# A change to a kernel

A Trainium2 kernel in Tile. Each change is traced through the code before it is run; then its result is given, and at the end why.

## The inputs

From the reference program:

~~~python
D_MODEL = 1024
BATCH = 1
SEQ = 512
DEPTH = 1
MIX_WIDTH = D_MODEL
DIFF_WIDTH = MIX_WIDTH // 2
GMLP_WIDTH = MIX_WIDTH - DIFF_WIDTH
DIFF_HEADS = 4
DIFF_HEAD_DIM = DIFF_WIDTH // (2 * DIFF_HEADS)
QK_WIDTH = DIFF_HEADS * DIFF_HEAD_DIM
GMLP_GROUPS = 8
GMLP_GROUP_DIM = GMLP_WIDTH // GMLP_GROUPS
CHUNK = 128
Q_BLOCK = 128
IN_WIDTH = 4 * QK_WIDTH + DIFF_WIDTH + 2 * GMLP_WIDTH
N_EXPERTS = 32
TOP_K = 4
D_FF = D_MODEL
SWIGLU_LIMIT = 7.0
SWIGLU_ALPHA = 1.702
EXPERT_BLOCK = 128
LN_EPS = 1e-5
DEEPNORM_ALPHA = (2.0 * DEPTH) ** 0.25
DEEPNORM_BETA = (8.0 * DEPTH) ** -0.25
kernel_name = "hybrid_diffattn_gmlp_moe_deepnorm"
_first_inputs = setup_inputs
_narrow_inputs = setup_inputs
~~~

The reference program's inputs, by name, type and shape:

~~~text
x: float32 [1, 512, 1024]
w_in: float32 [1, 1024, 2560]
lambda_q1: float32 [1, 64]
lambda_k1: float32 [1, 64]
lambda_q2: float32 [1, 64]
lambda_k2: float32 [1, 64]
subln_g: float32 [1, 128]
gmlp_ln_g: float32 [1, 512]
gmlp_ln_b: float32 [1, 512]
w_spatial: float32 [1, 8, 128, 128]
b_spatial: float32 [1, 8, 128]
w_o: float32 [1, 1024, 1024]
ln1_g: float32 [1, 1024]
ln1_b: float32 [1, 1024]
w_router: float32 [1, 1024, 32]
b_router: float32 [1, 32]
w_up: float32 [1, 32, 1024, 2048]
b_up: float32 [1, 32, 2048]
w_down: float32 [1, 32, 1024, 1024]
b_down: float32 [1, 32, 1024]
ln2_g: float32 [1, 1024]
ln2_b: float32 [1, 1024]
~~~

## The kernel

This version passes the check below. Parts that the changes do not touch are left out, as marked.

~~~python
import math
from contextlib import ExitStack
import concourse.bass as bass
from concourse import mybir
from concourse._compat import with_exitstack
from concourse.masks import make_identity
F32 = mybir.dt.float32
# ... lines 8 to 13 stand in the diff
PSUM = bass.MemoryType.PSUM
S = 512
D = 1024
NT = 4
KT = 8
NE = 32
ALPHA = 2.0 ** 0.25
EPS = 1e-5
# ... lines 22 to 27 left out
RAW_BUFS = 6
RING_N = 5
# ... lines 30 to 32 left out
RSQRT_SEED = float(0x5F3759DF - (1 << 22) + (1 << 30))
# ... lines 34 to 44 left out
        for _ in range(max(2, (len(stacked) + len(mid)) // k // 2)):
# ... lines 46 to 49 left out
def moe_layer(ctx, tc, x, w_in, lambda_q1, lambda_k1, lambda_q2, lambda_k2, subln_g, gmlp_ln_g,
# ... lines 51 to 54 left out
    psp = ctx.enter_context(tc.tile_pool(name="ps", bufs=1, space=PSUM))
    PG = psp.tile([128, 1024], F32, name="PG")
    PL = psp.tile([128, 1024], F32, name="PL")
    PD = psp.tile([128, 1024], F32, name="PD")
    X0 = psp.tile([128, 512], F32, name="X0")
    X1 = psp.tile([128, 512], F32, name="X1")
    xb = [X0, X1]
    count = {}
    def nxt(kind, n):
        count[kind] = count.get(kind, -1) + 1
        return count[kind] % n
    def xbank():
# ... lines 67 to 74 stand in the diff
            n *= v
        a = t[0:p, off:off + n]
        if len(shape) == 2:
            a = a.rearrange("p (a b) -> p a b", a=shape[0])
# ... lines 79 to 85 stand in the diff
    small = [0]
    def sm(*shape, p=128, dt=F32):
        n = 1
        for v in shape:
            n *= v
        o = small[0]
        small[0] += n
        assert small[0] <= SMALL_WORDS, small
        a = view(SM, o, *shape, p=p)
        return a if dt is F32 else a.bitcast(dt)
# ... lines 96 to 121 stand in the diff
    def load_part(g, j, parts):
        if g not in wraw:
            wraw[g] = view(raw_tile(), 0, 8, 512)
        n = 8 // parts
        nc.sync.dma_start(wraw[g][:, j * n:(j + 1) * n], win_v[:, j * n:(j + 1) * n, COL[g]:COL[g] + 512])
    def load_group(g, parts=2):
        for j in range(parts):
            load_part(g, j, parts)
    nc.sync.dma_start(xs[:, 0], x2[0:128])
    load_part("v", 0, 4)
    for i in range(1, NT):
# ... lines 133 to 140 stand in the diff
    ones = view(t_const, 128, 128)
    nc.gpsimd.memset(ones, 1.0)
    maskneg = view(t_const, 0, 128)
# ... lines 144 to 149 stand in the diff
    tri_str = view(t_const, 384, 128)
    nc.gpsimd.affine_select(out=tri_str, in_=ones, pattern=[[1, 128]], base=0,
                            channel_multiplier=-1, compare_op=OP.is_gt, fill=0.0)
    iota = words("iota", 128)
# ... lines 154 to 156 left out
    pcol = sm(1)
    nc.gpsimd.iota(pcol, pattern=[[0, 1]], base=0, channel_multiplier=1,
                   allow_small_or_imprecise_dtypes=True)
    xTh = view(BC, 0, 8, 512)
    xTl = view(BC, 4096, 8, 512)
    xs_v = xs.rearrange("p i (q k) -> p i q k", k=8)
    half_banks = [PD[:, 0:512], PD[:, 512:1024], X0, X1]
    for i in range(NT):
        ts_ = slice(i * 128, (i + 1) * 128)
        for hf in range(2):
            pt = half_banks[(2 * i + hf) % 4].rearrange("p (k t) -> p k t", k=4)
            for k in range(4):
# ... lines 169 to 186 stand in the diff
            for i in range(NT):
                ts_ = slice(i * 128, (i + 1) * 128)
                for kk in range(2):
                    kt = 2 * j + kk
                    nc.tensor.matmul(banks[i], xTh[:, kt, ts_], wh[:, kk], start=(kt == 0), stop=False)
                    nc.tensor.matmul(banks[i], xTh[:, kt, ts_], wl[:, kk], start=False, stop=False)
# ... lines 193 to 227 stand in the diff
    nc.vector.tensor_tensor(lprod[:, 1], lamv[:, 2], lamv[:, 3], op=OP.mult)
    nc.vector.tensor_reduce(lsum, lprod, axis=AX.X, op=OP.add)
    nc.scalar.activation(lsum, lsum, AF.Exp)
    nc.vector.scalar_tensor_tensor(nlam, lsum[:, 1:2], LAMBDA_INIT, lsum[:, 0:1],
# ... lines 232 to 377 stand in the diff
        if s == 0:
            return slice(FIXED_EXPERT, FIXED_EXPERT + 1)
        return bass.ds(nc.sync.value_load(eid[0:1, s:s + 1], min_val=0, max_val=NE - 1), 1)
    wu_l = w_up[0].rearrange("e (p k) f -> e p k f", p=128)
# ... lines 382 to 384 left out
    def load_up(e, part, heavy):
        raw = raw_tile()
        if heavy:
            dst = raw.rearrange("p (k g f) -> p k g f", k=8, g=2)
            for g in range(2):
                nc.sync.dma_start(dst[:, :, g], wu_h[e, :, :, g, part].rearrange("o p k f -> (o p) k f"))
        else:
            dst = raw.rearrange("p (k f) -> p k f", k=2)
            nc.sync.dma_start(dst, wu_l[e, :, part * 2:part * 2 + 2].rearrange("o p k f -> (o p) k f"))
        return raw
    def load_down(e, part, heavy):
        raw = raw_tile()
        if heavy:
            src = wd_h[e, :, :, part]
            dst = raw.rearrange("p (k f) -> p k f", k=8)
        else:
            src = wd_l[e, :, part * 4:part * 4 + 4]
# ... lines 402 to 409 stand in the diff
    st1 = sm(2, 6)
    mv1 = sm(2)
    nv1, rs1, t1 = sm(1), sm(1), sm(1)
    lg = view(t_r, 384, 2, 32)
    mx8 = sm(4, 8)
    ix8 = view(t_r, 448, 4, 8).bitcast(U32)
    nmx = sm(4)
    gs4 = sm(4)
    g4 = view(t_r, 480, 4, 4)
    idf = view(t_r, 496, 4, 4)
    t_k2 = words("k2", 1024)
# ... lines 421 to 424 left out
    G = view(t_r, 256, 4, 32)
    xrs = []
    for i in range(2):
        xrs.append(view(W, i * 1024, 1024))
# ... lines 429 to 444 stand in the diff
            nc.vector.bn_stats(st_[:, c], tv[:, c])
        nc.vector.bn_aggr(mv_, st_)
        nc.vector.tensor_scalar(nv_, mv_[:, 1:2], EPS, -0.5, op0=OP.add, op1=OP.mult)
        rsqrt(rs_, nv_, t_)
        nc.vector.scalar_tensor_tensor(t, t, mv_[:, 0:1], g, op0=OP.subtract, op1=OP.mult)
        nc.vector.scalar_tensor_tensor(t, t, rs_, b, op0=OP.mult, op1=OP.add)
    x1v = x1.rearrange("p i (q k) -> p i q k", k=8)
    def ln1_route(i, P):
        xr = xrs[i % 2]
        if i >= 2:
            nc.sync.dma_start(xr, x2[i * 128:(i + 1) * 128])
# ... lines 456 to 462 stand in the diff
                nc.tensor.transpose(tp[:, k], x1v[:, i, :, hf * 4 + k], ident)
            (nc.scalar.copy if hf == 0 else nc.vector.tensor_copy)(x1T[:, hf * 4:hf * 4 + 4], tp)
        lp = xbank()[:, 0:32]
        for k in range(KT):
            nc.tensor.matmul(lp, x1T[:, k], wr[:, k], start=(k == 0), stop=(k == 7))
        lgi = lg[:, i % 2]
        nc.vector.tensor_tensor(lgi, lp, brb, op=OP.add)
# ... lines 470 to 500 left out
    nc.vector.tensor_tensor(bmask[:, 0:3], bge[:, 0:3], bge[:, 1:4], op=OP.subtract)
    nc.vector.tensor_copy(bmask[:, 3:4], bge[:, 3:4])
    nc.vector.tensor_reduce(ecol, bge[:, 1:4], axis=AX.X, op=OP.add)
    nc.vector.scalar_tensor_tensor(ecol, ecol, -32.0, pcol, op0=OP.mult, op1=OP.add)
    for (dst, src) in ((ccol, ecol), (crow, e32)):
        nc.vector.tensor_scalar(dst, src, float(FIXED_EXPERT), 1e6, op0=OP.is_equal, op1=OP.mult)
        nc.vector.tensor_tensor(dst, dst, src, op=OP.subtract)
    cj = sm(1)
    ncj = sm(1)
    nc.vector.tensor_scalar_add(cj, pcol, float(S))
# ... lines 511 to 517 stand in the diff
        prev = P
    ln1_route(NT - 1, prev)
    for part in range(2, 4):
        raw_of[(0, "u", part)] = load_up(slot_expert(0), part, False)
    t_rt = raw_tile()
    rtn = [0]
    def rt(*shape, p=128):
        n = 1
        for v in shape:
# ... lines 527 to 534 left out
        rows = slice(b * 32, (b + 1) * 32)
# ... lines 536 to 543 left out
    def list_cols(lp, rows, dst=None):
# ... lines 545 to 590 left out
    nc.vector.tensor_reduce(rank, cmp_, axis=AX.X, op=OP.add)
# ... lines 592 to 617 left out
    tb = tokc.unsqueeze(2).to_broadcast([128, 4, 32])
# ... lines 619 to 622 left out
    nc.vector.scalar_tensor_tensor(R[:, :, :, 3], gsv, 1.0 / SWIGLU, R[:, :, :, 2].bitcast(F32),
                                   op0=OP.mult, op1=OP.subtract)
    onehot = words("p64", 32, F32R)
    nc.vector.tensor_copy(onehot, P4)
    heavy = [r for r in range(1, NE) if capacity(r) > 128]
    onehot_h = words("p64h", 2 * len(heavy), F32R).rearrange("p (g s) -> p g s", g=2)
# ... lines 629 to 635 stand in the diff
    nc.vector.tensor_scalar_add(braw[64:128], braw[64:128], 1.0)
    bup = words("bup", 1024, F32R)
    nc.scalar.copy(bup, braw)
    for b in (1, 3):
        rows = slice(b * 32, (b + 1) * 32)
        nc.vector.tensor_tensor(bup[rows], braw[rows], bup[rows].bitcast(F32), op=OP.subtract)
    oh = view(words("oh", 512, F32R), 0, 4, 128)
    t_xy = words("k2", 1024)
    ys.append(t_xy)
    def list_mask(s, blk, rows):
        for i in range(NT):
# ... lines 647 to 653 left out
    def transpose_half(dst, src, hf, rows):
        sv = src.rearrange("p (q k) -> p q k", k=8)
        tp = xbank()[:, 0:4 * rows].rearrange("p (k t) -> p k t", k=4)
# ... lines 657 to 673 left out
    class Slot:
        def __init__(self, s):
            self.s = s
            self.nblk = (capacity(s) + 127) // 128
            self.rows = capacity(s) // self.nblk
            self.stacked = self.rows <= 64
            self.down_psum = PD
            assert not self.stacked or self.rows == 64
            self.lists, self.xg, self.xT, self.aT, self.y = [], [], [], [], []
        def mask(self, b):
            list_mask(self.s, b, self.rows)
        def fetch(self, b):
            idx, gt, _ = list_rows(self.s, self.rows)
# ... lines 687 to 692 left out
        def t_a(self, b, hf):
            if hf == 0:
                self.aT.append(t_buf(self.rows))
            transpose_half(self.aT[b], act2[b][0:self.rows], hf, self.rows)
        def bias(self, P, gl, c0, start=True):
            ks = slice(gl * 64, gl * 64 + 64)
            nc.tensor.matmul(P, onehot[ks, self.s:self.s + 1].to_broadcast([64, self.rows]), bup[ks, c0:c0 + 512],
                             start=start, stop=False)
        def bias_h(self, P, gl, q):
            v = onehot_h[:, gl, self.s - heavy[0]:self.s - heavy[0] + 1].to_broadcast([128, self.rows])
            nc.tensor.matmul(P[:, gl * 256:gl * 256 + 256], v, bup[:, q * 256:q * 256 + 256], start=False, stop=False)
        def stacked_mm(self, P, T, k, hi, lo, first, last):
            both = T[:, k]
            for c in range(2):
# ... lines 707 to 721 stand in the diff
            def mm(*hl):
                for n, P in enumerate(Ps):
                    for c in range(2):
                        cs = slice(c * 512, (c + 1) * 512)
                        nc.tensor.matmul(P[0:64, cs], low_ident[64:128], hl[n][64:128, cs], start=False, stop=True)
            return copies, mm
        def act(self, q):
            if self.nblk == 1:
                r_ = slice(0, self.rows)
                return act2[0][r_], PG[r_], PL[r_]
            P = (PG, PL)[q % 2].rearrange("p (b n) -> p b n", b=2)
# ... lines 733 to 740 left out
        def out_a(self, hf):
# ... lines 742 to 744 left out
            else:
                if hf == 0:
                    self.y = [y_buf(), y_buf()]
                P = (PD, PL)[hf].rearrange("p (b n) -> p b n", b=2)
                for b in range(2):
                    nc.scalar.activation(self.y[b][:, hf * 512:hf * 512 + 512], P[:, b], AF.Copy,
                                         scale=self.lists[b][1])
# ... lines 752 to 754 left out
        def up_chunks(self):
            out_ = []
            if self.stacked:
                for kt in range(KT):
                    for gl in range(2):
                        def mm(hi, lo, kt=kt, gl=gl):
                            P = (PG, PL)[gl]
# ... lines 762 to 765 left out
                        def src(t, kt=kt, gl=gl):
# ... lines 767 to 769 left out
            elif self.nblk == 1:
                for kt in range(KT):
                    for gl in range(2):
                        P = (PG, PL)[gl][0:self.rows]
# ... lines 774 to 867 left out
    for hf in range(2):
# ... lines 869 to 872 left out
        P = (PD, PG, PL, PD)[i]
# ... lines 874 to 893 left out
    for (_, c0), (r1, c1) in zip(CAP_STEPS, CAP_STEPS[1:]):
# ... lines 895 to 899 left out
    nc.vector.tensor_reduce(nbc, gts, axis=AX.X, op=OP.add)
# ... lines 901 to 932 left out
    L = RING_N
# ... lines 934 to 936 left out
    def at(c, f, lead=L):
# ... lines 938 to 946 left out
        last = {}
# ... lines 948 to 963 left out
    for n, sl in enumerate(slots):
        nb = sl.nblk
        c0 = where[(n - 2, "u", 8 if nb == 1 else 2)] if n >= 2 else 0
# ... lines 967 to 987 left out
        for hf in range(nb):
# ... lines 989 to 994 left out
    def emit_splits(c, upto):
        while emitted[0] < min(upto, len(stream)):
            key, (part, src, shape, _), last = stream[emitted[0]]
            if key is None:
                if part > c:
                    return
                ready[emitted[0]] = src()
            else:
                ready[emitted[0]] = split_ring(src(raw_of[key + (part,)]), *shape)
            emitted[0] += 1
            if last:
# ... lines 1006 to 1011 stand in the diff
            emit_splits(c, c + 1)
            stream[c][1][3](*ready.pop(c))
            emit_splits(c + 1, limit(c + 1))
            for _, f in events.pop(c, []):
                f()
        for c in sorted(events):
            for _, f in events[c]:
                f()
    itm = sm(9)
# ... lines 1021 to 1029 left out
    with tc.For_i(0, trips, 1) as it:
# ... lines 1031 to 1053 left out
        def transposed(dst, src):
            sv = src.rearrange("p (q k) -> p q k", k=8)
            for hf in range(2):
                tp = xb[hf].rearrange("p (k t) -> p k t", k=4)
# ... lines 1058 to 1061 left out
        for c in range(4):
            P = (PG, PL)[c // 2][:, (c % 2) * 512:(c % 2) * 512 + 512]
# ... lines 1064 to 1070 left out
        nc.scalar.activation(sg, g, AF.Sigmoid, scale=SWIGLU)
# ... lines 1072 to 1080 left out
        nc.scalar.activation(y, PD, AF.Copy, scale=gt)
# ... lines 1082 to 1096 left out
def kernel(**inputs):
# ... lines 1098 to 1104 left out
    for name in _INS:
        a = _np.ascontiguousarray(inputs[name])
        arrays[f"in_{name}_dram"] = a
        args.append(nc.dram_tensor(f"in_{name}_dram", a.shape, _mybir.dt.from_np(a.dtype), kind="ExternalInput").ap())
    for i, (shape, dtype) in enumerate(_OUTS):
        dt = _mybir.dt.from_np(_np.dtype(dtype))
        args.append(nc.dram_tensor(f"out_{i}_dram", shape, dt, kind="ExternalOutput").ap())
# ... lines 1112 to 1116 left out
~~~

## The check

Each version is built for the chip and then run in the instruction-level simulator with its race detector on. The run must end, and the outputs must be finite and agree with the reference within bounds. A version can fail by a data race, a semaphore race, a deadlock, NaN or inf, wrong values, a read of memory that it has not written, or a refusal by the build. The simulator fills memory that was never written with NaN and refuses most reads of bytes that still belong to an earlier tile. Tile gives a tile its slot at its first write; tiles of one tag take their slots in the order in which the code first writes them, while other ready work may be reordered; a deadlock over slots is found when the kernel is built.

## Change 1, to the kernel above

~~~diff
--- before.py
+++ after.py
@@ -8,6 +8,7 @@
 F32R = mybir.dt.float32r
 I32 = mybir.dt.int32
 U32 = mybir.dt.uint32
+BF16 = mybir.dt.bfloat16
 AF = mybir.ActivationFunctionType
 OP = mybir.AluOpType
 AX = mybir.AxisListType
@@ -67,8 +68,9 @@
         return xb[nxt("x", 2)]
     def words(tag, n, dt=F32, bufs=1):
         return pool.tile([128, n], dt, tag=tag, bufs=bufs, name=f"{tag}_{nxt('tile', 1 << 30)}")
-    def raw_tile(dt=F32):
-        return words("raw", 4096, dt, bufs=RAW_BUFS)
+    def raw_tile(dt=F32, at=None):
+        j = nxt("raw", RAW_BUFS) if at is None else at
+        return words(f"raw{j}", 4096, dt)
     def view(t, off, *shape, p=128):
         n = 1
         for v in shape:
@@ -79,7 +81,7 @@
         elif len(shape) == 3:
             a = a.rearrange("p (a b c) -> p a b c", a=shape[0], b=shape[1])
         return a
-    ring = words("ring", RING_N * 2048, F32R)
+    ring = [words(f"ring{j}", 2048, F32R) for j in range(RING_N)]
     BC = words("bc", 8192, F32R)
     W = words("w", 6144)
     SM = words("small", SMALL_WORDS)
@@ -96,26 +98,36 @@
     def split_to(hi, lo, src, eng=nc.vector):
         nc.scalar.copy(hi, src)
         eng.tensor_tensor(lo, src, hi.bitcast(F32), op=OP.subtract)
+    ring_n = [3]
+    def ring_next():
+        return ring[nxt("ring", ring_n[0])]
+    def ring_new(j, dt=F32R):
+        ring[j] = words(f"ring{j}", 2048, dt)
+        return ring[j]
     def split_ring(src, *shape, eng=nc.vector):
-        o = nxt("ring", RING_N) * 2048
-        hi = view(ring, o, *shape)
-        lo = view(ring, o + 1024, *shape)
+        e = ring_next()
+        hi = view(e, 0, *shape)
+        lo = view(e, 1024, *shape)
         split_to(hi, lo, src, eng)
         return hi, lo
-    def rsqrt(y, nvh, t):
+    def rsqrt_steps(y, nvh, t):
         one = nvh.shape[-1] == 1
-        nc.vector.tensor_single_scalar(t.bitcast(I32), nvh.bitcast(I32), 1, op=OP.logical_shift_right)
-        nc.vector.tensor_scalar(y.bitcast(I32), t.bitcast(I32), -1.0, RSQRT_SEED, op0=OP.mult, op1=OP.add)
+        steps = [lambda: nc.vector.tensor_single_scalar(t.bitcast(I32), nvh.bitcast(I32), 1, op=OP.logical_shift_right),
+                 lambda: nc.vector.tensor_scalar(y.bitcast(I32), t.bitcast(I32), -1.0, RSQRT_SEED, op0=OP.mult,
+                                                 op1=OP.add)]
         for _ in range(3):
             if one:
-                nc.vector.scalar_tensor_tensor(t, y, nvh, y, op0=OP.mult, op1=OP.mult)
+                steps.append(lambda: nc.vector.scalar_tensor_tensor(t, y, nvh, y, op0=OP.mult, op1=OP.mult))
             else:
-                nc.vector.tensor_tensor(t, y, y, op=OP.mult)
-                nc.vector.tensor_tensor(t, t, nvh, op=OP.mult)
-            nc.vector.scalar_tensor_tensor(y, t, 1.5, y, op0=OP.add, op1=OP.mult)
+                steps.append(lambda: nc.vector.tensor_tensor(t, y, y, op=OP.mult))
+                steps.append(lambda: nc.vector.tensor_tensor(t, t, nvh, op=OP.mult))
+            steps.append(lambda: nc.vector.scalar_tensor_tensor(y, t, 1.5, y, op0=OP.add, op1=OP.mult))
+        return steps
+    def rsqrt(y, nvh, t):
+        for f in rsqrt_steps(y, nvh, t):
+            f()
     x2 = x[0]
     xs = view(raw_tile(), 0, 4, 1024)
-    t_hh = raw_tile()
     win_v = w_in[0].rearrange("(p k) f -> p k f", p=128)
     COL = {"q": 0, "k": 512, "v": 1024, "gu": 1536, "gv": 2048}
     wraw = {}
@@ -133,8 +145,27 @@
         nc.sync.dma_start(xs[:, i], x2[i * 128:(i + 1) * 128])
     for j in range(1, 4):
         load_part("v", j, 4)
+    load_group("gv")
+    gln = view(words("k2", 1024), 0, 2, 512)
+    nc.sync.dma_start(gln[:, 0], gmlp_ln_g.partition_broadcast(128))
+    nc.sync.dma_start(gln[:, 1], gmlp_ln_b.partition_broadcast(128))
+    t_lam = words("bup", 1024)
+    lamv = view(t_lam, 0, 4, 64)
+    for n, v in enumerate((lambda_q1, lambda_k1, lambda_q2, lambda_k2)):
+        nc.sync.dma_start(lamv[:, n], v.partition_broadcast(128))
+    gcol = sm(1)
+    nc.sync.dma_start(gcol, subln_g.rearrange("o e -> e o"))
+    bsp = sm(8)
+    nc.sync.dma_start(bsp, b_spatial[0].rearrange("g t -> t g"))
+    wsraw = view(W, 2048, 8, 128)
+    nc.sync.dma_start(wsraw, w_spatial[0].rearrange("g t s -> t g s"))
     load_group("q")
     load_group("k")
+    t_r = words("r", 512)
+    wr = view(t_r, 0, 8, 32)
+    nc.sync.dma_start(wr, w_router[0].rearrange("(p k) e -> p k e", p=128))
+    brb = sm(32)
+    nc.sync.dma_start(brb, b_router.partition_broadcast(128))
     ident = words("ident", 128)
     make_identity(nc, ident)
     t_const = words("oh", 512)
@@ -144,6 +175,10 @@
     nc.gpsimd.memset(maskneg, 0.0)
     nc.gpsimd.affine_select(out=maskneg, in_=maskneg, pattern=[[-1, 128]], base=0,
                             channel_multiplier=1, compare_op=OP.is_ge, fill=-1e30)
+    ident_b = words("lowid", 128, BF16)
+    nc.gpsimd.tensor_copy(ident_b, ident)
+    mask_b = words("zeros", 128, BF16)
+    nc.gpsimd.tensor_copy(mask_b, maskneg)
     tri_inc = view(t_const, 256, 128)
     nc.gpsimd.affine_select(out=tri_inc, in_=ones, pattern=[[1, 128]], base=0,
                             channel_multiplier=-1, compare_op=OP.is_ge, fill=0.0)
@@ -169,18 +204,16 @@
                 nc.tensor.transpose(pt[:, k], xs_v[:, i, :, hf * 4 + k], ident)
             ks = slice(hf * 4, hf * 4 + 4)
             split_to(xTh[:, ks, ts_], xTl[:, ks, ts_], pt)
-    def proj_T(g, banks):
-        for j in range(4):
-            wh, wl = split_ring(wraw[g][:, 2 * j:2 * j + 2], 2, 512)
-            for kk in range(2):
-                kt = 2 * j + kk
-                for c in range(4):
-                    cs = slice(c * 128, (c + 1) * 128)
-                    nc.tensor.matmul(banks[c], wh[:, kk, cs], xTh[:, kt], start=(kt == 0), stop=False)
-                    nc.tensor.matmul(banks[c], wh[:, kk, cs], xTl[:, kt], start=False, stop=False)
-                for c in range(4):
-                    cs = slice(c * 128, (c + 1) * 128)
-                    nc.tensor.matmul(banks[c], wl[:, kk, cs], xTh[:, kt], start=False, stop=(kt == 7))
+    def proj_T(g, c0, banks, j):
+        wv = wraw[g].rearrange("p k (c h f) -> p k h c f", c=2, h=2)
+        wh, wl = split_ring(wv[:, 2 * j:2 * j + 2, c0], 2, 2, 128)
+        for kk in range(2):
+            kt = 2 * j + kk
+            for c in range(2):
+                nc.tensor.matmul(banks[c], wh[:, kk, c], xTh[:, kt], start=(kt == 0), stop=False)
+                nc.tensor.matmul(banks[c], wh[:, kk, c], xTl[:, kt], start=False, stop=False)
+            for c in range(2):
+                nc.tensor.matmul(banks[c], wl[:, kk, c], xTh[:, kt], start=False, stop=(kt == 7))
     def proj_N(g, banks):
         for j in range(4):
             wh, wl = split_ring(wraw[g][:, 2 * j:2 * j + 2], 2, 512)
@@ -193,35 +226,11 @@
                     nc.tensor.matmul(banks[i], xTl[:, kt, ts_], wh[:, kk], start=False, stop=(kt == 7))
     gl_banks = [PG[:, 0:512], PG[:, 512:1024], PL[:, 0:512], PL[:, 512:1024]]
     proj_N("v", gl_banks)
-    t_v = raw_tile(F32R)
+    t_v = raw_tile(F32R, 5)
     vh, vl = view(t_v, 0, 4, 512), view(t_v, 2048, 4, 512)
     for i in range(NT):
         split_to(vh[:, i], vl[:, i], gl_banks[i])
-    proj_T("q", half_banks)
-    t_q = raw_tile(F32R)
-    qTh, qTl = view(t_q, 0, 4, 512), view(t_q, 2048, 4, 512)
-    for c in range(4):
-        split_to(qTh[:, c], qTl[:, c], half_banks[c])
-    lamv = view(t_hh, 0, 4, 64)
-    for n, v in enumerate((lambda_q1, lambda_k1, lambda_q2, lambda_k2)):
-        nc.sync.dma_start(lamv[:, n], v.partition_broadcast(128))
-    wsraw = view(t_hh, 256, 8, 128)
-    nc.sync.dma_start(wsraw, w_spatial[0].rearrange("g t s -> t g s"))
-    gcol = sm(1)
-    nc.sync.dma_start(gcol, subln_g.rearrange("o e -> e o"))
-    bsp = sm(8)
-    nc.sync.dma_start(bsp, b_spatial[0].rearrange("g t -> t g"))
-    t_r = words("r", 512)
-    wr = view(t_r, 0, 8, 32)
-    nc.sync.dma_start(wr, w_router[0].rearrange("(p k) e -> p k e", p=128))
-    brb = sm(32)
-    nc.sync.dma_start(brb, b_router.partition_broadcast(128))
-    proj_T("k", gl_banks)
-    t_k = raw_tile(F32R)
-    kTh, kTl = view(t_k, 0, 4, 512), view(t_k, 2048, 4, 512)
-    for c in range(4):
-        split_to(kTh[:, c], kTl[:, c], gl_banks[c])
-    lprod = view(t_hh, 2304, 2, 64)
+    lprod = view(t_lam, 256, 2, 64)
     lsum = sm(2)
     nlam = sm(1)
     nc.vector.tensor_tensor(lprod[:, 0], lamv[:, 0], lamv[:, 1], op=OP.mult)
@@ -232,146 +241,327 @@
                                    op0=OP.subtract, op1=OP.subtract)
     gcol8 = sm(1)
     nc.vector.tensor_scalar_mul(gcol8, gcol, 1.0 - LAMBDA_INIT)
-    t_ws = raw_tile(F32R)
-    wsTh = view(t_ws, 0, 8, 128)
-    wsTl = view(t_ws, 1024, 8, 128)
-    wsm = view(t_hh, 1280, 8, 128)
+    proj_N("gv", half_banks)
+    wsTh = view(ring[3], 0, 8, 128)
+    wsTl = view(ring[3], 1024, 8, 128)
+    wsm = view(W, 3072, 8, 128)
     for half in range(2):
-        pt = xbank().rearrange("p (g t) -> p g t", g=4)
+        pt = (PL[:, 0:512], PL[:, 512:1024])[half].rearrange("p (g t) -> p g t", g=4)
         for g in range(4):
             nc.tensor.transpose(pt[:, g], wsraw[:, half * 4 + g], ident)
         nc.vector.tensor_tensor(wsm[:, half * 4:half * 4 + 4], pt,
                                 tri_inc.unsqueeze(1).to_broadcast([128, 4, 128]), op=OP.mult)
     split_to(wsTh, wsTl, wsm)
-    t_a = raw_tile(F32R)
-    aTh, aTl = view(t_a, 0, 4, 512), view(t_a, 2048, 4, 512)
-    load_group("gv")
-    load_group("gu")
-    oT = view(W, 4096, 4, 512)
-    mx = sm(4, 2)
-    ssum = sm(4, 2)
-    rs = sm(4, 2)
-    def scores(h):
-        for i in range(NT):
-            n = (i + 1) * 128
-            rows = slice((h % 2) * 64, (h % 2) * 64 + 64)
-            sc = PD.rearrange("p (b n) -> p b n", b=2)
-            qs = slice(i * 128, (i + 1) * 128)
-            for b in range(2):
-                c = 2 * b + h // 2
-                nc.tensor.matmul(sc[:, b, 0:n], qTh[rows, c, qs], kTh[rows, c, 0:n], start=True, stop=False)
-                nc.tensor.matmul(sc[:, b, 0:n], qTh[rows, c, qs], kTl[rows, c, 0:n], start=False, stop=False)
-                nc.tensor.matmul(sc[:, b, 0:n], qTl[rows, c, qs], kTh[rows, c, 0:n], start=False, stop=True)
-            nc.vector.tensor_tensor(sc[:, :, n - 128:n], sc[:, :, n - 128:n],
-                                    maskneg.unsqueeze(1).to_broadcast([128, 2, 128]), op=OP.add)
-            u = nxt("softmax", 4)
-            nc.vector.tensor_reduce(mx[:, u], sc[:, :, 0:n], axis=AX.X, op=OP.max)
-            nc.vector.tensor_scalar_mul(mx[:, u], mx[:, u], -0.125)
-            p = view(W, (u % 2) * 1024, 2, 512)
-            for b in range(2):
-                nc.scalar.activation(p[:, b, 0:n], sc[:, b, 0:n], AF.Exp, bias=mx[:, u, b:b + 1],
-                                     scale=0.125, accum_out=ssum[:, u, b:b + 1])
-            nc.vector.reciprocal(rs[:, u], ssum[:, u])
-            nc.vector.tensor_tensor(rs[:, u, 1:2], rs[:, u, 1:2], nlam, op=OP.mult)
-            nc.vector.tensor_scalar_mul(p[:, 0, 0:n], p[:, 0, 0:n], rs[:, u, 0:1])
-            nc.vector.scalar_tensor_tensor(p[:, 0, 0:n], p[:, 1, 0:n], rs[:, u, 1:2], p[:, 0, 0:n],
-                                           op0=OP.mult, op1=OP.add)
-            tp = xbank().rearrange("p (j t) -> p j t", j=4)
-            for j in range(i + 1):
-                nc.tensor.transpose(tp[:, j], p[:, 0, j * 128:(j + 1) * 128], ident)
-            split_to(aTh[:, 0:i + 1, qs], aTl[:, 0:i + 1, qs], tp[:, 0:i + 1])
-    def av(h):
-        o = xbank()
-        es = slice(h * 128, (h + 1) * 128)
-        for j in range(NT):
-            q = slice(j * 128, 512)
-            nc.tensor.matmul(o[:, q], vh[:, j, es], aTh[:, j, q], start=(j == 0), stop=False)
-            nc.tensor.matmul(o[:, q], vh[:, j, es], aTl[:, j, q], start=False, stop=False)
-            nc.tensor.matmul(o[:, q], vl[:, j, es], aTh[:, j, q], start=False, stop=(j == 3))
-        nc.scalar.copy(oT[:, h], o)
-    for h in range(4):
-        scores(h)
-        av(h)
-    zero = words("k2", 1024)
+    gvb = view(W, 2048, 4, 512)
+    t_vn = raw_tile(F32R, 1)
+    vnh, vnl = view(t_vn, 0, 4, 512), view(t_vn, 2048, 4, 512)
+    st = sm(4, 6)
+    mv = sm(4, 2)
+    nv4, rstd, t4 = sm(4), sm(4), sm(4)
+    for i in range(NT):
+        nc.scalar.activation(gvb[:, i], half_banks[i], AF.Gelu)
+        nc.vector.bn_stats(st[:, i], gvb[:, i])
+        nc.vector.bn_aggr(mv[:, i], st[:, i])
+    nc.vector.tensor_scalar(nv4, mv[:, :, 1], EPS, -0.5, op0=OP.add, op1=OP.mult)
+    rsqrt(rstd, nv4, t4)
+    for i in range(NT):
+        nc.vector.scalar_tensor_tensor(gvb[:, i], gvb[:, i], mv[:, i, 0:1], gln[:, 0], op0=OP.subtract, op1=OP.mult)
+        nc.vector.scalar_tensor_tensor(gvb[:, i], gvb[:, i], rstd[:, i:i + 1], gln[:, 1], op0=OP.mult, op1=OP.add)
+        split_to(vnh[:, i], vnl[:, i], gvb[:, i])
+    t_q = raw_tile(F32R, 0)
+    t_k = raw_tile(F32R, 2)
+    qTh, qTl = view(t_q, 0, 4, 512), view(t_q, 2048, 4, 512)
+    kTh, kTl = view(t_k, 0, 4, 512), view(t_k, 2048, 4, 512)
+    def proj_qk(g, c0, P, parts=range(4)):
+        th, tl = (qTh, qTl) if g == "q" else (kTh, kTl)
+        banks = [P[:, 0:512], P[:, 512:1024]]
+        for j in parts:
+            proj_T(g, c0, banks, j)
+            if j == 3:
+                for n in range(2):
+                    split_to(th[:, c0 + 2 * n], tl[:, c0 + 2 * n], banks[n])
+    proj_qk("q", 0, PG)
+    zb = gvb
+    for gg in range(2):
+        zt = [PL[:, 0:256], X0[:, 0:256], PL[:, 512:768], X1[:, 0:256]]
+        for g4 in range(4):
+            g = gg * 4 + g4
+            gs = slice(g * 64, (g + 1) * 64)
+            nc.tensor.matmul(zt[g4], wsTh[:, g], vnh[:, :, gs], start=True, stop=False)
+            nc.tensor.matmul(zt[g4], wsTh[:, g], vnl[:, :, gs], start=False, stop=False)
+            nc.tensor.matmul(zt[g4], wsTl[:, g], vnh[:, :, gs], start=False, stop=True)
+            nc.scalar.activation(zb[:, :, gs], zt[g4].rearrange("p (c d) -> p c d", c=4),
+                                 AF.Identity, bias=bsp[:, g:g + 1])
+    zero = words("bup", 1024)
     nc.gpsimd.memset(zero, 0.0)
     x1d = tc.dram_tile([S + 128, D], F32, name="x1d")
     accd = tc.dram_tile([S + 128, D], F32, name="accd")
     nc.sync.dma_start(x1d[S:S + 128], zero)
     nc.sync.dma_start(accd[S:S + 128], zero)
-    gln = view(words("bup", 1024), 0, 2, 512)
-    nc.sync.dma_start(gln[:, 0], gmlp_ln_g.partition_broadcast(128))
-    nc.sync.dma_start(gln[:, 1], gmlp_ln_b.partition_broadcast(128))
-    proj_N("gv", gl_banks)
-    gvb = view(W, 2048, 4, 512)
-    t_vn = raw_tile(F32R)
-    vnh, vnl = view(t_vn, 0, 4, 512), view(t_vn, 2048, 4, 512)
-    st = sm(4, 6)
-    mv = sm(4, 2)
-    nv4, rstd, t4 = sm(4), sm(4), sm(4)
-    for i in range(NT):
-        nc.scalar.activation(gvb[:, i], gl_banks[i], AF.Gelu)
-        nc.vector.bn_stats(st[:, i], gvb[:, i])
-        nc.vector.bn_aggr(mv[:, i], st[:, i])
-    nc.vector.tensor_scalar(nv4, mv[:, :, 1], EPS, -0.5, op0=OP.add, op1=OP.mult)
-    rsqrt(rstd, nv4, t4)
-    for i in range(NT):
-        nc.vector.tensor_scalar(gvb[:, i], gvb[:, i], mv[:, i, 0:1], rstd[:, i:i + 1],
-                                op0=OP.subtract, op1=OP.mult)
-        nc.vector.tensor_tensor(gvb[:, i], gvb[:, i], gln[:, 0], op=OP.mult)
-        nc.gpsimd.tensor_tensor(gvb[:, i], gvb[:, i], gln[:, 1], op=OP.add)
-        split_to(vnh[:, i], vnl[:, i], gvb[:, i])
-    zb = gvb
-    for gg in range(2):
-        zt = PD.rearrange("p (g n) -> p g n", g=4)
-        for g4 in range(4):
-            g = gg * 4 + g4
-            gs = slice(g * 64, (g + 1) * 64)
-            nc.tensor.matmul(zt[:, g4], wsTh[:, g], vnh[:, :, gs], start=True, stop=False)
-            nc.tensor.matmul(zt[:, g4], wsTh[:, g], vnl[:, :, gs], start=False, stop=False)
-            nc.tensor.matmul(zt[:, g4], wsTl[:, g], vnh[:, :, gs], start=False, stop=True)
-            nc.scalar.activation(zb[:, :, gs], zt[:, g4].rearrange("p (c d) -> p c d", c=4),
-                                 AF.Identity, bias=bsp[:, g:g + 1])
-    proj_N("gu", gl_banks)
+    wraw["gu"] = view(raw_tile(at=1), 0, 8, 512)
+    load_group("gu")
+    wo_v = w_o[0].rearrange("(k p) f -> p k f", p=128)
+    woraw, woh, wol = [None, None], [None, None], [None, None]
+    def load_wo(hf, at):
+        woraw[hf] = view(raw_tile(at=at), 0, 4, 1024)
+        nc.sync.dma_start(woraw[hf], wo_v[:, hf * 4:hf * 4 + 4])
+    proj_qk("k", 0, PD)
+    oT = view(W, 4096, 4, 512)
+    mx = sm(4, 2)
+    ssum = sm(16, 2)
+    rs = sm(4, 1)
     mixh = view(BC, 0, 8, 512)
     mixl = view(BC, 4096, 8, 512)
-    sq = view(W, 0, 4, 512)
-    sel = sm(4, 4)
-    nc.gpsimd.memset(sel, 0.0)
-    for h in range(4):
-        nc.gpsimd.memset(sel[:, h, h:h + 1], 1.0)
-    for h in range(4):
-        nc.scalar.activation(sq[:, h], oT[:, h], AF.Square)
-    mp = xbank()
-    for h in range(4):
-        nc.tensor.matmul(mp[0:4], sel[:, h], sq[:, h], start=(h == 0), stop=(h == 3))
-    t_ub = raw_tile()
-    msv = view(t_ub, 2048, 3, 512, p=4)
-    nc.vector.tensor_scalar(msv[:, 0], mp[0:4], -0.5 / 128.0, -0.5 * EPS, op0=OP.mult, op1=OP.add)
-    rsqrt(msv[:, 1], msv[:, 0], msv[:, 2])
-    for h in range(4):
-        rp_ = xbank()
-        nc.tensor.matmul(rp_, ident[0:4, h:h + 1].to_broadcast([4, 128]), msv[:, 1], start=True, stop=True)
-        nc.vector.scalar_tensor_tensor(oT[:, h], oT[:, h], gcol8, rp_, op0=OP.mult, op1=OP.mult)
-        split_to(mixh[:, h], mixl[:, h], oT[:, h])
-    woraw = [view(raw_tile(), 0, 4, 1024) for _ in range(2)]
-    wo_v = w_o[0].rearrange("(k p) f -> p k f", p=128)
-    for hf in range(2):
-        nc.sync.dma_start(woraw[hf], wo_v[:, hf * 4:hf * 4 + 4])
-    ub = view(t_ub, 0, 4, 512)
-    for i in range(NT):
-        nc.scalar.activation(ub[:, i], gl_banks[i], AF.Gelu)
-        nc.vector.tensor_tensor(ub[:, i], ub[:, i], zb[:, i], op=OP.mult)
-        tp = xbank().rearrange("p (k t) -> p k t", k=4)
+    t_p = words("bup", 1024)
+    pbuf = [view(W, 0, 2, 512), view(W, 1024, 2, 512), view(t_p, 0, 2, 512)]
+    class Attend:
+        def __init__(self, u):
+            self.u, self.h, self.i = u, u // NT, u % NT
+            self.n = (self.i + 1) * 128
+            self.qs = slice(self.i * 128, self.n)
+            self.sc = (PG, PD)[u % 2].rearrange("p (b n) -> p b n", b=2)
+            self.p = pbuf[u % 3]
+            self.aT = view(ring[4], (u % 2) * 1024, 2, 4, 128)
+        def s_mm(self):
+            h, n, sc, qs = self.h, self.n, self.sc, self.qs
+            rows = slice((h % 2) * 64, (h % 2) * 64 + 64)
+            for b in range(2):
+                c = 2 * b + h // 2
+                nc.tensor.matmul(sc[:, b, 0:n], qTh[rows, c, qs], kTh[rows, c, 0:n], start=True, stop=False)
+                nc.tensor.matmul(sc[:, b, 0:n], qTh[rows, c, qs], kTl[rows, c, 0:n], start=False, stop=False)
+                nc.tensor.matmul(sc[:, b, 0:n], qTl[rows, c, qs], kTh[rows, c, 0:n], start=False, stop=False)
+                nc.tensor.matmul(sc[:, b, n - 128:n], ident_b, mask_b, start=False, stop=True)
+        def s_max(self):
+            u, n, sc = self.u, self.n, self.sc
+            nc.vector.tensor_reduce(mx[:, u % 4], sc[:, :, 0:n], axis=AX.X, op=OP.max)
+            nc.vector.tensor_scalar_mul(mx[:, u % 4], mx[:, u % 4], -0.125)
+        def s_exp(self):
+            u, n, sc, p = self.u, self.n, self.sc, self.p
+            for b in range(2):
+                nc.scalar.activation(p[:, b, 0:n], sc[:, b, 0:n], AF.Exp, bias=mx[:, u % 4, b:b + 1],
+                                     scale=0.125, accum_out=ssum[:, u, b:b + 1])
+        def s_mix(self):
+            u, n, p = self.u, self.n, self.p
+            r = rs[:, u % 4]
+            nc.vector.reciprocal(r, ssum[:, u, 1:2])
+            nc.vector.scalar_tensor_tensor(r, ssum[:, u, 0:1], nlam, r, op0=OP.mult, op1=OP.mult)
+            nc.vector.scalar_tensor_tensor(p[:, 0, 0:n], p[:, 1, 0:n], r, p[:, 0, 0:n], op0=OP.mult, op1=OP.add)
+        def t_mm(self):
+            self.tp = X0.rearrange("p (j t) -> p j t", j=4)[:, 0:self.i + 1]
+            for j in range(self.i + 1):
+                nc.tensor.transpose(self.tp[:, j], self.p[:, 0, j * 128:(j + 1) * 128], ident)
+        def t_split(self):
+            split_to(self.aT[:, 0, 0:self.i + 1], self.aT[:, 1, 0:self.i + 1], self.tp)
+        def v_mm(self):
+            h, i, aT, o = self.h, self.i, self.aT, X1[:, 0:128]
+            es = slice(h * 128, (h + 1) * 128)
+            for j in range(i + 1):
+                nc.tensor.matmul(o, vh[:, j, es], aT[:, 0, j], start=(j == 0), stop=False)
+                nc.tensor.matmul(o, vh[:, j, es], aT[:, 1, j], start=False, stop=False)
+                nc.tensor.matmul(o, vl[:, j, es], aT[:, 0, j], start=False, stop=(j == i))
+        def v_out(self):
+            nc.scalar.copy(oT[:, self.h, self.qs], X1[:, 0:128])
+    msv = sm(3, 4)
+    t_n = words("k2", 1024)
+    later = []
+    def split_later(hi, lo, src):
+        nc.scalar.copy(hi, src)
+        later.append(lambda: nc.vector.tensor_tensor(lo, src, hi.bitcast(F32), op=OP.subtract))
+    def flush():
+        while later:
+            later.pop(0)()
+    def rms_square(h):
+        nc.scalar.activation(view(t_n, 0, 512), oT[:, h], AF.Square)
+    drops = []
+    def drip(n):
+        for _ in range(min(n, len(drops))):
+            drops.pop(0)()
+    def rms_sums(h):
+        sq = view(t_n, 0, 512)
+        for i in range(NT):
+            nc.tensor.matmul(X1[:, 128 + i:129 + i], sq[:, i * 128:(i + 1) * 128], ones[:, 0:1], start=True, stop=True)
+        s0 = ssum[:, 4 * h:4 * h + 4, 0]
+        y, v, t = msv[:, 1], msv[:, 0], msv[:, 2]
+        nc.vector.scalar_tensor_tensor(y, s0, -0.5 * EPS, s0, op0=OP.mult, op1=OP.mult)
+        nc.vector.scalar_tensor_tensor(v, X1[:, 128:132], -0.5 / 128.0, y, op0=OP.mult, op1=OP.add)
+        drops.extend(rsqrt_steps(y, v, t))
+    def rms_rows(h):
+        for i in range(NT):
+            nc.tensor.matmul(X0[:, i * 128:(i + 1) * 128], msv[:, 1, i:i + 1].to_broadcast([128, 128]), ident,
+                             start=True, stop=True)
+        nc.vector.scalar_tensor_tensor(oT[:, h], oT[:, h], gcol8, X0, op0=OP.mult, op1=OP.mult)
+    def mix_attn(h, split=split_later):
+        split(mixh[:, h], mixl[:, h], oT[:, h])
+    gu_s = view(ring_new(3, F32), 0, 4, 512)
+    def gate(i):
+        nc.vector.tensor_tensor(gu_s[:, i], gu_s[:, i], zb[:, i], op=OP.mult)
+    def mix_gated(i):
+        tp = xb[i % 2].rearrange("p (k t) -> p k t", k=4)
         for k in range(4):
-            nc.tensor.transpose(tp[:, k], ub[:, i, k * 128:(k + 1) * 128], ident)
+            nc.tensor.transpose(tp[:, k], gu_s[:, i, k * 128:(k + 1) * 128], ident)
         ts_ = slice(i * 128, (i + 1) * 128)
         split_to(mixh[:, 4:8, ts_], mixl[:, 4:8, ts_], tp)
-    woh, wol = [], []
-    for hf in range(2):
-        woh.append(view(raw_tile(F32R), 0, 4, 1024))
-        wol.append(view(raw_tile(F32R), 0, 4, 1024))
-        for k in range(4):
-            split_to(woh[hf][:, k], wol[hf][:, k], woraw[hf][:, k])
+    def wo_part(i, kt, first, last):
+        P = (PL, PG, PD, PL)[i]
+        ts_ = slice(i * 128, (i + 1) * 128)
+        for n, (m, w) in enumerate(((mixh, woh), (mixh, wol), (mixl, woh))):
+            for c in range(2):
+                cs = slice(c * 512, (c + 1) * 512)
+                nc.tensor.matmul(P[:, cs], m[:, kt, ts_], w[kt // 4][:, kt % 4, cs],
+                                 start=(first and n == 0), stop=(last and n == 2))
+        return P
+    def alloc_wo(hf, jh, jl):
+        woh[hf], wol[hf] = (view(raw_tile(F32R, j), 0, 4, 1024) for j in (jh, jl))
+    def split_wo(hf, k, split=split_later):
+        split(woh[hf][:, k], wol[hf][:, k], woraw[hf][:, k])
+    att = [Attend(u) for u in range(16)]
+    qk = [("q", j) for j in range(4)] + [("k", j) for j in range(4)]
+    qkw = [None] * 8
+    def qk_split(f, split=split_later):
+        g, j = qk[f]
+        wv = wraw[g].rearrange("p k (c h f) -> p k h c f", c=2, h=2)
+        e = ring_next()
+        qkw[f] = view(e, 0, 2, 2, 128), view(e, 1024, 2, 2, 128)
+        split(*qkw[f], wv[:, 2 * j:2 * j + 2, 1])
+    def qk_mm(f, kk):
+        banks = [PL[:, 0:512], PL[:, 512:1024]]
+        wh, wl = qkw[f]
+        kt = 2 * qk[f][1] + kk
+        for c in range(2):
+            nc.tensor.matmul(banks[c], wh[:, kk, c], xTh[:, kt], start=(kt == 0), stop=False)
+            nc.tensor.matmul(banks[c], wh[:, kk, c], xTl[:, kt], start=False, stop=False)
+        for c in range(2):
+            nc.tensor.matmul(banks[c], wl[:, kk, c], xTh[:, kt], start=False, stop=(kt == 7))
+    def qk_out(g):
+        th, tl = (qTh, qTl) if g == "q" else (kTh, kTl)
+        for n in range(2):
+            split_later(th[:, 1 + 2 * n], tl[:, 1 + 2 * n], PL[:, 512 * n:512 * n + 512])
+        flush()
+    guw = {}
+    def gu_split(f, split=split_later):
+        j = f % 4
+        e = ring_next()
+        guw[f] = view(e, 0, 2, 512), view(e, 1024, 2, 512)
+        split(*guw[f], wraw["gu"][:, 2 * j:2 * j + 2])
+    def gu_mm(f, kk):
+        wh, wl = guw[f]
+        kt = 2 * (f % 4) + kk
+        for n in range(2):
+            i = 2 * (f // 4) + n
+            ts_ = slice(i * 128, (i + 1) * 128)
+            P = PL[:, n * 512:n * 512 + 512]
+            nc.tensor.matmul(P, xTh[:, kt, ts_], wh[:, kk], start=(kt == 0), stop=False)
+            nc.tensor.matmul(P, xTh[:, kt, ts_], wl[:, kk], start=False, stop=False)
+            nc.tensor.matmul(P, xTl[:, kt, ts_], wh[:, kk], start=False, stop=(kt == 7))
+    def gu_out(half):
+        nc.scalar.copy(gu_s[:, 2 * half:2 * half + 2], PL.rearrange("p (i f) -> p i f", i=2))
+    GU_SPLIT = [4, 5, 6, 7, 9, 10, 11, 12]
+    def fill(k):
+        f = k + 2
+        if f < 8:
+            if f < 6:
+                qk_split(f + 2)
+            qk_mm(f, 0)
+            qk_mm(f, 1)
+            if f % 4 == 3:
+                qk_out(qk[f][0])
+            if f == 4:
+                load_wo(0, 3)
+        if 6 <= k < 15:
+            g0, g1 = (max(0, 2 * k - 13), min(8, 2 * k - 11)) if k < 11 else (2 * k - 14, 2 * k - 12)
+            for g in range(g0, g1):
+                gu_mm(g // 2, g % 2)
+        if k in GU_SPLIT:
+            gu_split(GU_SPLIT.index(k))
+        if k in (10, 14):
+            gu_out((k - 10) // 4)
+        if k >= 5 and k % 4 == 1:
+            rms_sums(k // 4 - 1)
+        if k == 13:
+            alloc_wo(0, 4, 1)
+        if k in (13, 14, 15):
+            split_wo(0, k - 13)
+        if k >= 4 and k % 4 == 0:
+            rms_square(k // 4 - 1)
+        if k in (7, 11):
+            drip(99)
+            rms_rows(k // 4 - 1)
+        if k == 13:
+            load_wo(1, 0)
+        if k == 14:
+            mix_attn(0)
+            mix_attn(1)
+    with tc.manual_schedule():
+        qk_split(0)
+        qk_split(1)
+        flush()
+        for k in range(-2, 16):
+            late = k == 6
+            if k < 14 and not late:
+                att[k + 2].s_mm()
+                att[k + 2].s_max()
+            drip(2)
+            if k >= 0:
+                att[k].t_mm()
+                att[k].t_split()
+            drip(2)
+            if k >= 1:
+                att[k - 1].v_mm()
+                att[k - 1].v_out()
+            if k < 14 and not late:
+                att[k + 2].s_exp()
+            if -1 <= k < 15:
+                att[k + 1].s_mix()
+            flush()
+            drip(2)
+            if late:
+                att[k + 2].s_mm()
+                att[k + 2].s_max()
+                att[k + 2].s_exp()
+            fill(k)
+        flush()
+        for kt in range(2):
+            wo_part(0, kt, kt == 0, False)
+        drip(99)
+        att[15].v_mm()
+        att[15].v_out()
+        rms_rows(2)
+        rms_square(3)
+        for kt in range(2):
+            wo_part(1, kt, kt == 0, False)
+        mix_attn(2, split_to)
+        rms_sums(3)
+        drip(99)
+        for i in range(2):
+            nc.scalar.activation(gu_s[:, 2 * i:2 * i + 2], gu_s[:, 2 * i:2 * i + 2], AF.Gelu)
+        for kt in range(2):
+            wo_part(2, kt, kt == 0, False)
+        gate(0)
+        wo_part(0, 2, False, False)
+        rms_rows(3)
+        mix_attn(3, split_to)
+        split_wo(0, 3, split_to)
+        alloc_wo(1, 2, 3)
+        mix_gated(0)
+        wo_part(1, 2, False, False)
+        gate(1)
+        mix_gated(1)
+        split_wo(1, 0, split_to)
+        wo_part(2, 2, False, False)
+        wo_part(0, 3, False, False)
+        split_wo(1, 1, split_to)
+        gate(2)
+        mix_gated(2)
+        split_wo(1, 2, split_to)
+        wo_part(1, 3, False, False)
+        split_wo(1, 3, split_to)
+        gate(3)
+        mix_gated(3)
+        wo_part(2, 3, False, False)
+    def wo_rest(i):
+        for kt in range(4 if i < 3 else 0, KT):
+            P = wo_part(i, kt, kt == 0, kt == 7)
+        return P
     raw_of = {}
     eid = sm(32, p=1, dt=I32)
     def slot_expert(s):
@@ -402,8 +592,8 @@
             dst = raw.rearrange("p (k f) -> p k f", k=4)
         nc.sync.dma_start(dst, src.rearrange("o p k f -> (o p) k f"))
         return raw
-    t_b = raw_tile()
-    ln1 = view(t_b, 0, 2, 1024)
+    ln1 = view(ring_new(0, F32), 0, 2, 1024)
+    t_xT = ring_new(1, F32)
     nc.sync.dma_start(ln1[:, 0], ln1_g.partition_broadcast(128))
     nc.sync.dma_start(ln1[:, 1], ln1_b.partition_broadcast(128))
     x1 = view(W, 2048, 4, 1024)
@@ -429,16 +619,6 @@
         nc.sync.dma_start(xrs[i], x2[i * 128:(i + 1) * 128])
     for part in range(2):
         raw_of[(0, "u", part)] = load_up(slot_expert(0), part, False)
-    def wo_tile(i):
-        P = (PG, PL, PD, PG)[i]
-        ts_ = slice(i * 128, (i + 1) * 128)
-        for kt in range(KT):
-            for n, (m, w) in enumerate(((mixh, woh), (mixh, wol), (mixl, woh))):
-                for c in range(2):
-                    cs = slice(c * 512, (c + 1) * 512)
-                    nc.tensor.matmul(P[:, cs], m[:, kt, ts_], w[kt // 4][:, kt % 4, cs],
-                                     start=(kt == 0 and n == 0), stop=(kt == 7 and n == 2))
-        return P
     def layer_norm_rows(t, st_, mv_, nv_, rs_, t_, g, b):
         tv = t.rearrange("p (c n) -> p c n", c=2)
         for c in range(2):
@@ -456,7 +636,7 @@
         nc.vector.scalar_tensor_tensor(x1[:, i], xr, ALPHA, P, op0=OP.mult, op1=OP.add)
         layer_norm_rows(x1[:, i], st1, mv1, nv1, rs1, t1, ln1[:, 0], ln1[:, 1])
         nc.sync.dma_start(x1d[i * 128:(i + 1) * 128], x1[:, i])
-        x1T = view(t_b, 2048 + (i % 2) * 1024, 8, 128)
+        x1T = view(t_xT, (i % 2) * 1024, 8, 128)
         for hf in range(2):
             tp = xbank().rearrange("p (k t) -> p k t", k=4)
             for k in range(4):
@@ -511,7 +691,7 @@
     nc.vector.tensor_scalar_mul(ncj, cj, -1.0)
     prev = None
     for i in range(NT):
-        P = wo_tile(i)
+        P = wo_rest(i)
         if prev is not None:
             ln1_route(i - 1, prev)
             gates(i - 1)
@@ -629,7 +809,7 @@
     nc.vector.tensor_scalar(onehot_h[:, 1], P4[:, heavy[0]:heavy[-1] + 1], bge[:, 2:3], None, op0=OP.mult)
     nc.vector.tensor_tensor(onehot_h[:, 0], P4[:, heavy[0]:heavy[-1] + 1], onehot_h[:, 1].bitcast(F32),
                             op=OP.subtract)
-    zeros = words("zeros", 64, mybir.dt.bfloat16)
+    zeros = words("zeros", 128, BF16)
     nc.vector.memset(zeros, 0.0)
     low_ident = words("lowid", 64, F32R)
     nc.vector.tensor_copy(low_ident, ident[:, 64:128])
@@ -707,15 +887,14 @@
                 cs = slice(c * 512, (c + 1) * 512)
                 nc.tensor.matmul(P[:, cs], both, hi[:, cs], start=first, stop=False)
                 if last:
-                    nc.tensor.matmul(P[64:128, cs], zeros, zeros[:, 0:1].to_broadcast([128, 512]),
+                    nc.tensor.matmul(P[64:128, cs], zeros[:, 0:64], zeros[:, 0:1].to_broadcast([128, 512]),
                                      start=False, stop=True)
             for c in range(2):
                 cs = slice(c * 512, (c + 1) * 512)
                 nc.tensor.matmul(P[0:64, cs], both[:, 0:64], lo[:, cs], start=False, stop=False)
         def fold(self, Ps):
             def copies():
-                o = nxt("ring", RING_N) * 2048
-                hl = view(ring, o, 2, 1024)
+                hl = view(ring_next(), 0, 2, 1024)
                 for n, P in enumerate(Ps):
                     nc.scalar.copy(hl[64:128, n], P[64:128])
                 return hl[:, 0], hl[:, 1]
@@ -1006,6 +1185,10 @@
                 issue_load()
     def limit(c):
         return min([c + L] + [q + 1 + lead for q in range(c - 1, c + L) for lead, _ in events.get(q, [])])
+    ring_n[0] = RING_N
+    count["ring"] = -1
+    for j in (0, 1, 3):
+        ring_new(j)
     with tc.manual_schedule():
         emit_splits(0, limit(0))
         for c in range(len(stream)):
~~~

### Trace

1. Hunks in order.
- `BF16` is added.
- `raw_tile` moves from one tag with 6 bufs to tags `raw0..raw5` with one buf each, plus `at`.
- `ring` becomes five one-buf tags; `ring_next` cycles over 3 until a reset to 5.
- `rsqrt_steps` defers the rsqrt operations.
- Loads move earlier: `gln` (k2), `lamv` (bup), `wsraw` (W 2048).
- bf16 `ident_b` (lowid) and `mask_b` (zeros) are added.
- `proj_T` handles two chunks per call.
- Attention is pipelined under `manual_schedule` over PG, PD, PL, X0, X1, ring3, ring4.
- `ln1` and `t_xT` go to ring0 and ring1; `wo_tile` becomes `wo_part` and `wo_rest`.
- `zeros` is widened; `fold` uses `ring_next`; ring 0, 1 and 3 are renewed.

2. Raw tags. The counter gives xs raw0, v raw1, gv raw2, q raw3, k raw4. Can a successor's first write precede the holder's last read?
- raw0: xs ends with the transposes; `t_q` is last read by `att[15].s_mm` at k=13; `load_wo(1, 0)` comes in `fill(13)`, after it.
- raw1: v raw, then `t_vn`, written after `proj_N("v")`; gu raw is loaded after the `zt` matmuls; its last split is k=12; `wol[0]` is written in the flush of k=14.
- raw2: gv raw, `t_k` (last read k=13), then `woh[1]`.
- raw3: q raw is last split by `qk_split(3)` in `fill(-1)`, flushed at k=0; `load_wo(0, 3)` is at k=2; `split_wo(0, 3, split_to)` precedes the first write of `wol[1]`.
- raw4: `qk_split(7)` in `fill(3)`, flushed k=4; `woh[0]` at k=13.
- raw5: `t_v` lives until `att[15].v_mm`.
The first `load_up` calls take raw5 and raw0, the next two raw1 and raw2, held by `wol[0]` and `woh[1]`; these are issued after `ln1_route(NT - 1, prev)`, behind all `wo_rest`. The raw0 load waits on `split_wo(1, 3)`, whose input DMA was issued at k=13. No cycle appears.

3. Small tags. bup: `t_lam`, `zero`, `t_p`, first written by `att[2].s_exp`, after the two `zero` DMAs. k2: `gln`, then `t_n` at k=4. `mask_b` and `ident_b` finish at k=13, long before `zeros` and `low_ident`. Each holder is done before its successor writes.

4. Ring slots. The four projections before the schedule make 16 calls, so `qk_split(f)` takes slot (16+f)%3: 1,2,0,1,2,0,1,2. `fill(k)` writes the hi of f+2 and then runs `qk_mm(f)`; slots differ by 2 mod 3. The slot of f+2 held f-1, consumed in the previous fill. The lo of f+2 is flushed in iteration k+1 and used in `fill(k+2)`. For gu, split f takes slot f%3. At k=4, slot 0 held qk 5, used in `fill(3)`; k=5, slot 1 held qk 6, used in `fill(4)`; k=6, slot 2 held qk 7, used in `fill(5)`.

5. gu ranges: k=6 gives g0, k=7 g1-2, k=8 g3-4, k=9 g5-6, k=10 g7, k=11 g8-9, k=14 g14-15. Split 3 (k=7, slot 0) follows the last use of split 0 (g1) in the same fill. Split 4 (k=9, slot 1) follows g3; split 5 (k=10, slot 2) follows g5; split 6 (k=11, slot 0) follows g7; split 7 (k=12, slot 1) follows g9. Use of split 4 at k=11, 5 at k=12, 7 at k=14: each lo is flushed by then. `gu_out(0)` at k=10 reads PL before g8 restarts it.

6. Head chunks. The rearrange `(c h f)` puts chunk 2c+h at `wv[:, k, h, c]`, stored in `th[:, c0 + 2 * n]`. Heads 2 and 3 need chunks 1 and 3: q at k=1, k in `fill(5)`, while `att[8].s_mm` runs at k=6. The indices agree with `c = 2 * b + h // 2`.

7. Score banks. `att[k+2]` writes PG or PD by parity; the exp of `att[k]` ran at k-2. `mx[u%4]` is consumed in the same iteration. `p`: `att[k+2].s_exp` writes buffer (k+2)%3, last read by `att[k-1].t_mm` at k-1. The mask matmul adds onto columns n-128:n, which the `start=True` matmul wrote, so it accumulates. The Trainium skill (PSUM — Partial Sum Buffer) states that a matmul without the first flag adds where the bit is set. Both operands are bf16 in SBUF. For i=3 both maps fill a bank each, 512 columns.

8. X1 sharing. `v_mm` opens and closes its group on `X1[:, 0:128]` inside one call; `rms_sums` writes columns 128:132 as single start-stop matmuls in `fill`, and reads them at once. No open group loses its bits. Are the N=1 matmuls legal? `sq` and `ones` are plain F32 views, not F32R; the old code also used fp32 operands, with N=512. The Trainium skill does not say whether fp32 N=1 is refused; this stays open. X0: `rms_rows` in `fill(7)` follows `t_split` of k=7, which uses the undeferred `split_to`.

9. Normalisation. Old output per token: o = p0/s0 + nlam·p1/s1. New: r = s0·nlam/s1, so the output is s0·o. The variance term is -0.5(Σ(s0·o)²/128 + EPS·s0²), so rsqrt gives 1/(s0·sqrt(ms+EPS)); s0 cancels. `ssum[:, 4h:4h+4, 0]` is per token on partitions, as are the sums. The broadcast matmul against `ident` gives out[m,t] = y[t,i], matching the columns of `oT`.

10. Timing of rms. Head 0 ends with `att[3].v_out` at k=4, before `fill(4)` squares it; sums at k=5, rows at k=7 after `drip(99)`. Head 1: 8, 9, 11. Head 2: square 12, sums 13, rows after the loop, before `rms_sums(3)` overwrites `msv`. `t_n` is rewritten at k=8, after its reader at k=5.

11. BC reuse. `mix_attn(0)` overwrites `xTh[:, 0]` at k=14 after `gu_mm` g14-15 and `gu_out(1)`; the lo parts flush at k=15. `split_wo(0, 2)` of k=15 is flushed by the `flush()` after the loop. `wo_part(i, 2)` follows `mix_attn(2)`; `wo_part(0, 3)` follows `mix_attn(3)` and `split_wo(0, 3)`. Banks PL, PG, PD are free: last score reads were k=12 and 13. `mix_gated` uses X0/X1 only. `wo_rest(3)` restarts PL after `ln1_route(0)` read it.

12. W reuse. `wsraw` (2048:3072) and `wsm` (3072:4096) are consumed by the transposes and `split_to(wsTh, wsTl, wsm)` before `gvb` overwrites them. The two-step norm (x-μ)·g, then ·rstd+b equals the old one. `zt` uses four separate banks. `xrs` overwrite `pbuf` only after attention.

13. Ring renewal. ring3 passes from `wsT` to `gu_s` (first write k=10) to the new F32R tile. ring0 goes to `ln1` after the last gu matmul, then is renewed; `ln1` and `t_xT` are read only in `ln1_route` among the printed lines. `raw_tile` order in the expert stream and `SMALL_WORDS` lie in omitted lines. By printed lines `sm` grows by roughly 24+12-16-4 words; SBUF grows by under 0.2 KiB in `zeros`.

14. Weighing. No printed line gives a certain fault. The open risks, in order met: a build refusal (N=1 fp32 matmul, `sm` assert), then a slot deadlock in the expert stream now that raw slots are fixed per tag. The riskiest new access is the overwrite of BC by `mix_attn(0)`, closed by its place after the `gu_mm` loop in `fill(14)`. The forecast is a pass.

Verdict before the run: it passes the check (chance of passing: 66 in 100).

### Result

The version passed the check.

## Why change 1 passed

A near version read memory that it had not written, or went out of bounds:

~~~text
RuntimeError: Attempt to read data for sbuf tensor raw0_32_1302 (id: 38) accessed memory that's potentially conflicting with
  - raw0_26_553 (line 70, id: 32)
~~~

From that version to this one:

~~~diff
--- before.py
+++ after.py
@@ -254,5 +254,5 @@
     split_to(wsTh, wsTl, wsm)
     gvb = view(W, 2048, 4, 512)
-    t_vn = raw_tile(F32R, 0)
+    t_vn = raw_tile(F32R, 1)
     vnh, vnl = view(t_vn, 0, 4, 512), view(t_vn, 2048, 4, 512)
     st = sm(4, 6)
@@ -269,5 +269,5 @@
         nc.vector.scalar_tensor_tensor(gvb[:, i], gvb[:, i], rstd[:, i:i + 1], gln[:, 1], op0=OP.mult, op1=OP.add)
         split_to(vnh[:, i], vnl[:, i], gvb[:, i])
-    t_q = raw_tile(F32R, 1)
+    t_q = raw_tile(F32R, 0)
     t_k = raw_tile(F32R, 2)
     qTh, qTl = view(t_q, 0, 4, 512), view(t_q, 2048, 4, 512)
@@ -299,5 +299,5 @@
     nc.sync.dma_start(x1d[S:S + 128], zero)
     nc.sync.dma_start(accd[S:S + 128], zero)
-    wraw["gu"] = view(raw_tile(at=0), 0, 8, 512)
+    wraw["gu"] = view(raw_tile(at=1), 0, 8, 512)
     load_group("gu")
     wo_v = w_o[0].rearrange("(k p) f -> p k f", p=128)
@@ -479,5 +479,5 @@
             rms_sums(k // 4 - 1)
         if k == 13:
-            alloc_wo(0, 4, 0)
+            alloc_wo(0, 4, 1)
         if k in (13, 14, 15):
             split_wo(0, k - 13)
@@ -488,5 +488,5 @@
             rms_rows(k // 4 - 1)
         if k == 13:
-            load_wo(1, 1)
+            load_wo(1, 0)
         if k == 14:
             mix_attn(0)
@@ -520,4 +520,5 @@
                 att[k + 2].s_exp()
             fill(k)
+        flush()
         for kt in range(2):
             wo_part(0, kt, kt == 0, False)
~~~

The weak place is the deferred low half. `split_later` writes `hi` at once and only queues the write of `lo` in `later`, which `flush()` emits. `split_wo(0, k - 13)` runs in `fill` at k=13, 14 and 15, behind that trip's `flush()`. The first two low halves go out at k=14 and k=15. The third, `wol[0][:, 2]`, has no later trip. The `flush()` after the loop emits it before `wo_part(0, 2, False, False)` reads it, and no later `flush()` is printed.

The near version lacks that line, so those bytes were never written under the new tile. Counting the printed `words` calls, tile 26 is `wraw["gu"]` and tile 32 is `wol[0]`. In the near version, `raw_tile(at=0)` and `alloc_wo(0, 4, 0)` put both on raw0, which matches `raw0_26_553` and `raw0_32_1302`. The message does not name the reading instruction; it is likely `wo_part(0, 2, ...)`. This version places the same pair on raw1, so the tag is not what protects it.

The rule comes from the code and the message: a queued write exists only once it is flushed, and the simulator refuses most reads of bytes that still belong to the earlier tile. On a chip, gu weights would likely be multiplied in as the low part (not run).

The trace in hindsight. Step 11 decided it: "`split_wo(0, 2)` of k=15 is flushed by the `flush()` after the loop". Step 14 named the BC overwrite as the riskiest access instead of this one.

Step 4 says the lo of f+2 "is flushed in iteration k+1". For f=3, the lo of `qk_split(5)` goes out earlier, through the `flush()` in `qk_out` inside `fill(1)`.

The result settles, for build and simulator only, the N=1 fp32 matmuls (step 8), the `sm` assert and the slot order of the expert stream (steps 13 and 14). Step 13 rested on left-out lines, as did the `load_up` slots in step 2.

To carry over. When a change queues writes in a list that a software-pipelined loop drains each trip, follow the entries queued in the last trip and find the drain that stands before their first reader.
